# A change to a kernel

A Trainium2 kernel in raw Bass. Each change is traced through the code before it is run; then its result is given, and at the end why.

## The inputs

From the reference program:

~~~python
D_MODEL = 2048
BATCH = 1
SEQ = 256
DEPTH = 1
SSM_EXPAND = 2
D_INNER = SSM_EXPAND * D_MODEL
SSM_HEAD_DIM = 64
SSM_HEADS = D_INNER // SSM_HEAD_DIM
SSM_GROUPS = 8
SSM_STATE = 128
SSM_CONV = 4
SSM_CHUNK = 128
SSM_GN = SSM_GROUPS * SSM_STATE
SSM_CONV_DIM = D_INNER + 2 * SSM_GN
ATTN_HEADS = 32
ATTN_KV_HEADS = 4
ATTN_HEAD_DIM = 64
ATTN_GROUP = ATTN_HEADS // ATTN_KV_HEADS
ATTN_WIDTH = ATTN_HEADS * ATTN_HEAD_DIM
KV_WIDTH = ATTN_KV_HEADS * ATTN_HEAD_DIM
WINDOW = 128
N_BRANCH = 2
D_FF = 5632
FFN_CONV = 3
NORM_EPS = 1e-5
IN_SPLITS = (D_INNER, D_INNER + SSM_CONV_DIM, D_INNER + SSM_CONV_DIM + SSM_HEADS,
             D_INNER + SSM_CONV_DIM + SSM_HEADS + ATTN_WIDTH,
             D_INNER + SSM_CONV_DIM + SSM_HEADS + ATTN_WIDTH + KV_WIDTH,
             D_INNER + SSM_CONV_DIM + SSM_HEADS + ATTN_WIDTH + 2 * KV_WIDTH)
IN_PROJ_DIM = D_INNER + SSM_CONV_DIM + SSM_HEADS + ATTN_WIDTH + 2 * KV_WIDTH + N_BRANCH * D_MODEL
def setup_inputs(seed: int = 0) -> dict:
    key = jax.random.key(seed)
    ks = jax.random.split(key, 20)
    f32 = jnp.float32
    L = DEPTH
    def nrm(k, shape, scale):
        return jax.random.normal(k, shape, f32) * scale
    dt0 = jnp.exp(jax.random.uniform(ks[5], (L, SSM_HEADS), f32, np.log(1e-3), np.log(1e-1)))
    dt_bias = dt0 + jnp.log(-jnp.expm1(-dt0))
    return {
        'x': nrm(ks[0], (BATCH, SEQ, D_MODEL), 1.0),
        'attn_norm_w': 1.0 + nrm(ks[1], (L, D_MODEL), 0.02),
        'w_in': nrm(ks[2], (L, D_MODEL, IN_PROJ_DIM), D_MODEL ** -0.5),
        'ssm_conv_w': nrm(ks[3], (L, SSM_CONV, SSM_CONV_DIM), SSM_CONV ** -0.5),
        'ssm_conv_b': nrm(ks[4], (L, SSM_CONV_DIM), 0.02),
        'dt_bias': dt_bias,
        'a_log': jnp.log(jax.random.uniform(ks[6], (L, SSM_HEADS), f32, 1.0, 16.0)),
        'd_skip': 1.0 + nrm(ks[7], (L, SSM_HEADS), 0.02),
        'ssm_norm_w': 1.0 + nrm(ks[8], (L, D_INNER), 0.02),
        'attn_sinks': nrm(ks[9], (L, ATTN_HEADS), 0.5),
        'w_ssm_out': nrm(ks[10], (L, D_INNER, D_MODEL), D_INNER ** -0.5),
        'w_attn_out': nrm(ks[11], (L, ATTN_WIDTH, D_MODEL), ATTN_WIDTH ** -0.5),
        'w_o': nrm(ks[12], (L, D_MODEL, D_MODEL), D_MODEL ** -0.5),
        'ffn_norm_w': 1.0 + nrm(ks[13], (L, D_MODEL), 0.02),
        'w_ffn_in': nrm(ks[14], (L, D_MODEL, 2 * D_FF), D_MODEL ** -0.5),
        'ffn_conv_w': nrm(ks[15], (L, FFN_CONV, D_FF), FFN_CONV ** -0.5),
        'ffn_conv_b': nrm(ks[16], (L, D_FF), 0.02),
        'w_ffn_out': nrm(ks[17], (L, D_FF, D_MODEL), D_FF ** -0.5),
        'final_norm_w': 1.0 + nrm(ks[18], (D_MODEL,), 0.02),
    }
def setup_inputs(seed=0):
    import zlib
    import numpy as np
    out = dict(_drawn_inputs(seed))
    spreads = {}
    factors = {'attn_norm_w': 3.119,
     'ssm_conv_b': 3.874,
     'd_skip': 64.0,
     'ssm_norm_w': 5.382,
     'attn_sinks': 12.249,
     'ffn_norm_w': 3.886,
     'ffn_conv_b': 5.672,
     'final_norm_w': 8.07}
    for name, (base, spread) in spreads.items():
        noise = np.random.default_rng([zlib.crc32(name.encode()), seed]).standard_normal(out[name].shape)
        drawn = base * np.exp(spread * noise) if base else spread * noise
        out[name] = __import__('jax').numpy.asarray(drawn.astype(out[name].dtype))
    for name, factor in factors.items():
        out[name] = (out[name] * factor).astype(out[name].dtype)
    return out
~~~

## The kernel

This version passes the check below. Parts that the changes do not touch are left out, as marked.

~~~python
from contextlib import ExitStack
import concourse.bass as bass
from concourse import mybir
F32 = mybir.dt.float32
F32R = mybir.dt.float32r
ALU = mybir.AluOpType
ACT = mybir.ActivationFunctionType
AX = mybir.AxisListType
ds = bass.ds
P = 128
SEQ = 256
TT = SEQ // P
D = 2048
KD = D // P
DI = 4096
SH, HD = 64, 64
G, NS = 8, 128
HG = SH // G
GW = DI // G
# ... lines 20 to 22 left out
TAPS, FTAPS = 4, 3
EPS = 1e-5
BIG = 3.0e38
C_Z = 0
C_X = C_Z + DI
C_B = C_X + DI
C_C = C_B + G * NS
C_DT = C_C + G * NS
# ... lines 31 to 36 left out
W2 = 256
W5 = 512
U_DT = 0
U_KV = U_DT + 2
U_G, G_UN = U_KV + 8, 20
U_X, X_UN = U_G + G_UN * G, 16
U_Q, Q_UN = U_X + X_UN, 8
U_M, M_UN, M_IT = U_Q + Q_UN * (KVH - 1), 40, D // W5
U_O = U_M + M_UN * M_IT - 8
U_F, F_UN, F_IT = U_O + 32, 8, FF // W2
U_E, E_UN, E_IT = U_F + F_UN * F_IT, 2 * (FF // P) // 2, 2
UNITS = U_E + E_UN * E_IT
# ... lines 49 to 60 stand in the diff
_at = 0
for _n, _w in (("attn_norm", KD), ("ffn_norm", KD), ("conv_w", 48 * TAPS), ("conv_b", 48),
               ("ssm_norm", DI // P), ("ffn_conv_w", KF * FTAPS), ("ffn_conv_b", KF),
               ("dt_bias", 1), ("a_log", 1), ("d_skip", SH), ("sinks", AH)):
# ... lines 65 to 67 left out
def build(nc, x, params, w_in, w_ssm, w_attn, w_o, w_fi, w_fo, fnorm, out):
# ... lines 69 to 72 left out
    with ExitStack() as ctx:
        top = (nc.sbuf_base + 511) // 512 * 512
        end = nc.sbuf_usable_end
        def place(name, shape, at, dt=F32):
            size = 4
            for s in shape[1:]:
                size *= s
            assert at + size <= end, (name, at + size, end)
            return nc.alloc_sbuf_tensor_at(name, shape, dt, offset=at), (at + size + 31) // 32 * 32
# ... lines 82 to 87 left out
        ident, top = place("ident", [P, P], top)
# ... lines 89 to 93 left out
        rstd1, top = place("rstd1", [P, TT], top)
# ... lines 95 to 103 left out
        sgs, tail = place("sgs", [P, TT, W5], region + 112 * KB)
        sga, _ = place("sga", [P, TT, W5], tail)
# ... lines 106 to 119 left out
        dec, a = place("dec", [P, HG, 3, P], region + 32 * KB)
        cbm, a = place("cbm", [P, 3, P], a)
        ysum, a = place("ysum", [P, SEQ], a)
        act_rows, a = place("act_rows", [SH, SEQ], a)
# ... lines 124 to 130 stand in the diff
        assert a <= region + 80 * KB
        ysq, a = place("ysq", [P, 4, SEQ], region + 80 * KB)
        ktok, a = place("ktok", [P, TT, KVH, 2, HD], region + 80 * KB)
        dtw, a = place("dtw", [SH, 8, SEQ], a)
# ... lines 135 to 145 left out
        cum_rows = nc.dram_tensor("cum_rows", (G, HG * SEQ), F32, kind="Internal").ap()
# ... lines 147 to 154 left out
        sqo, a = place("sqo", [P, W5], a)
# ... lines 156 to 158 left out
        ps = ctx.enter_context(nc.psum_tensor("ps", [P, 8, 512], F32))
        A, B, M = 0, 2, 4
        def sem(name):
            return ctx.enter_context(nc.semaphore(name))
        raw_landed = [sem(f"raw_landed{i}") for i in range(SLOTS)]
        hi_ready, lo_ready, unit_used = sem("hi_ready"), sem("lo_ready"), sem("unit_used")
        pair_free = {A: sem("pair_a_free"), B: sem("pair_b_free")}
        x_landed = [[sem(f"x_landed{t}{j}") for j in range(2)] for t in range(TT)]
        h1_landed = [sem(f"h1_landed{t}") for t in range(TT)]
        par_landed, fw_landed = sem("par_landed"), sem("fw_landed")
        consts_ready, squares_done = sem("consts_ready"), sem("squares_done")
        mean_ready, rstd_ready = sem("mean_ready"), sem("rstd_ready")
        panel_added, rb_ready, rt_turned = sem("panel_added"), sem("rb_ready"), sem("rt_turned")
        norm_turned, uh_ready, u_ready = sem("norm_turned"), sem("uh_ready"), sem("u_ready")
        dt_abs, dt_exp, dt_done, dt_turned, dtt_ready = (sem("dt_abs"), sem("dt_exp"), sem("dt_done"),
                                                         sem("dt_turned"), sem("dtt_ready"))
        cum_done, acol_ready, cum_stored = sem("cum_done"), sem("acol_ready"), sem("cum_stored")
        k_turned, kdup_ready, k_cur, v_cur = sem("k_turned"), sem("kdup_ready"), sem("k_cur"), sem("v_cur")
        q_scaled = sem("q_scaled")
        scores_done, logits_done, max_ready = sem("scores_done"), sem("logits_done"), sem("max_ready")
# ... lines 179 to 185 stand in the diff
        y_summed, y_meaned, y_mean_ready, y_rstd = sem("y_summed"), sem("y_meaned"), sem("y_mean_ready"), sem("y_rstd")
        y_spread, y_rt, y_kept = sem("y_spread"), sem("y_rt"), sem("y_kept")
        ah_ready, al_ready = sem("ah_ready"), sem("al_ready")
        half_kept, cs_ready = sem("second_half_kept"), sem("cs_ready")
        sgs_ready, sga_ready = sem("sgs_ready"), sem("sga_ready")
        merged, m_turned, mh_ready, ml_ready = sem("merged"), sem("m_turned"), sem("mh_ready"), sem("ml_ready")
        gs_ready, fconv_first, fconv_done, gelu_ready = (
            sem("gs_ready"), sem("fconv_first"), sem("fconv_done"), sem("gelu_ready"))
        ht_ready, hh_ready, hl_ready = sem("ht_ready"), sem("hh_ready"), sem("hl_ready")
        tile0_done = sem("tile0_done")
        y_final, out_written = (sem("y_final_vector"), sem("y_final_scalar")), sem("out_written")
# ... lines 197 to 200 left out
        def _(sp):
# ... lines 202 to 210 left out
            def stream(s, d, name, k0, kt, c, w):
                load(s, d, wv[name][:, k0:k0 + kt, ds(c, w)], kt, w).then_inc(raw_landed[s % SLOTS], 16)
            def columns(s, d, name, c, k):
                for i in range(k // 4):
                    stream(s + i, d, name, 4 * i, 4, c, W2)
            def rows(s, d, name, c, k):
                for i in range(k // 2):
                    stream(s + i, d, name, 2 * i, 2, c, W5)
            for i in range(2):
# ... lines 220 to 222 left out
                stream(U_DT + i, 0, "in", 8 * i, 8, C_DT, P)
            rows(U_KV, 0, "in", C_K, KD)
            def group(g, d):
                for i in range(4):
# ... lines 227 to 235 stand in the diff
            group(0, 0)
            sp.wait_ge(acol_ready, 1)
            sp.dma_start(cum_rows.rearrange("g (h n) -> (g h) n", h=HG), act_rows[:]).then_inc(cum_stored, 16)
            group_end(0, 0)
            sp.wait_ge(cum_stored, 16)
            row_load(0)
            for g in range(1, G):
                group(g, g * G_UN)
                sp.wait_ge(rows_used, g)
                row_load(g)
                group_end(g, g * G_UN)
            columns(U_X, 0, "in", C_Q, KD)
            columns(U_X + 4, 0, "in", C_Q + W2, KD)
            rows(U_X + 8, 0, "in", C_GS, KD)
            with sp.Fori(1, KVH) as q:
                for j in range(2):
                    columns(U_Q + 4 * j, (q - 1) * Q_UN, "in", q * (2 * W2) + (C_Q + j * W2), KD)
            def merge_block(d, n):
                rows(U_M, d, "ssm", n, DI // P)
                rows(U_M + 16, d, "in", n + C_GA, KD)
                rows(U_M + 24, d, "attn", n, KD)
            with sp.Fori(0, M_IT - 1) as m:
                merge_block(m * M_UN, m * W5)
                rows(U_M + 32, m * M_UN, "in", m * W5 + (C_GS + W5), KD)
            merge_block((M_IT - 1) * M_UN, (M_IT - 1) * W5)
            rows(U_O, 0, "o", 0, KD)
# ... lines 262 to 264 left out
            for j in range(1, 4):
                rows(U_O + 8 * j, 0, "o", j * W5, KD)
            sp.dma_start(fw[:], fnorm.to_broadcast([P, D])).then_inc(fw_landed, 16)
            with sp.Fori(0, F_IT) as f:
                d = f * F_UN
                columns(U_F, d, "fi", f * W2, KD)
                columns(U_F + 4, d, "fi", f * W2 + FF, KD)
            with sp.Fori(0, E_IT) as e:
                for j in range(2):
                    rows(U_E + (KF // 2) * j, e * E_UN, "fo", e * (2 * W5) + j * W5, KF)
# ... lines 275 to 280 left out
        def _(po):
            po.memset(neghalf[:], -0.5)
            po.memset(inv_w[:], 1.0 / GW)
            po.memset(ident[:], 0.0)
# ... lines 285 to 291 left out
            po.affine_select(out=ident[:], in_=ident[:], compare_op=ALU.not_equal, fill=1.0,
# ... lines 293 to 322 left out
            def q_scaled_in(j, pair, n):
                po.wait_ge(pair_free[pair], n)
                q = qT[:, 2 * j:2 * j + 2, :]
                po.tensor_tensor(q, q, rt[:, None, :].to_broadcast([P, 2, SEQ]), ALU.mult).then_inc(q_scaled, 1)
# ... lines 327 to 342 left out
        def _(act):
            def hi_of(s, d):
                act.wait_ge(raw_landed[s % SLOTS], d * 4 + 16 * (s // SLOTS + 1))
                if s >= SLOTS:
                    act.wait_ge(unit_used, d + (s - SLOTS + 1))
                act.activation(hi[:, s % SLOTS, :], raw[:, s % SLOTS, :], ACT.Copy).then_inc(hi_ready, 1)
            def half_keep(pair, done):
                act.wait_ge(unit_used, done)
                act.activation(hb[:], ps[:, pair:pair + 2, SEQ:2 * SEQ], ACT.Copy).then_inc(half_kept, 1)
# ... lines 352 to 358 left out
            def norm_hi(name, base, panel):
                for k in range(4 * panel, 4 * panel + 4):
                    act.wait_ge(norm_turned, base + k + 1)
                    act.activation(uHL[:, k, 0, :], ps[:, M + k % 4, 0:SEQ], ACT.Identity,
                                   scale=pcol(name, k)).then_inc(uh_ready, 1)
# ... lines 364 to 372 left out
            act.wait_ge(unit_used, U_KV)
# ... lines 374 to 377 left out
            act.activation(dtw[:, 1, :], dtw[:, 1, :], ACT.Exp, scale=-1.0)
# ... lines 379 to 390 left out
            def att_turned(h, i):
                act.wait_ge(probs_turned, h * 4 + (i + 1))
                act.activation(pT[:, i % 2], ps[:, M + 2:M + 4, :].rearrange("p b n -> p (b n)")[:, 0:6 * P],
                               ACT.Copy).then_inc(pt_ready, 1)
            def att_keep(h, i):
                act.wait_ge(pv_done, h * 4 + (i + 1))
                act.activation(acts[:, ds(h * 4 + (NSM + i), 1), :].rearrange("p a n -> p (a n)"),
                               ps[:, M + 3, SEQ:2 * SEQ], ACT.Copy).then_inc(attn_out, 1)
            def att_side(h, u, older=True, newer=True):
                if u == 1 and older:
# ... lines 401 to 403 left out
                if u == 3:
                    if older:
# ... lines 406 to 409 left out
                if u == 5:
                    if older:
# ... lines 412 to 419 left out
            def conv_start(n, tiles):
                act.wait_ge(cs_ready, n)
                for i, (slot, ch) in enumerate(tiles):
                    act.activation(cv[:, slot, :], cs[:, i, :], ACT.Identity,
                                   scale=pcol("conv_w", ch * TAPS + (TAPS - 1)), bias=pcol("conv_b", ch)) \
                        .then_inc(conv_first, 1)
            def silu_conv(k):
                act.wait_ge(conv_done, k * 3 + 3)
# ... lines 428 to 435 stand in the diff
                for h in range(HG):
                    act.activation(dec[:, h, 2 * c, :], rows_b[:, h, c, :], ACT.Relu, scale=-1.0,
                                   bias=acol[:, c, ds(k * HG + h, 1)])
            def decays(k):
                act.drain()
                for c in (0, 2):
                    act.activation(dec[:, :, c, :], dec[:, :, c, :], ACT.Exp, scale=-1.0)
# ... lines 443 to 446 left out
                last.then_inc(decay_ready, 1)
            def rows_done(k):
                act.wait_ge(decay_ready, k + 1)
                act.sem_inc(rows_used, 1)
# ... lines 451 to 468 stand in the diff
                        conv_start(g * 3 + 2, ((0, g * 4), (1, g * 4 + 1)))
                    if u == 15:
                        conv_start(g * 3 + 3, ((2, g * 4 + 2), (3, g * 4 + 3)))
                    body(u)
            def ssd_side(k, u, at_squares=16):
                if u == 0:
                    drops(k, 0)
# ... lines 476 to 484 stand in the diff
                if u == 6:
                    rows_done(k)
                if u == at_squares:
                    y_squares(k)
            def keys_side(u):
                if u == 2:
                    act.wait_ge(unit_used, U_G)
                    act.wait_ge(rb_ready, 1)
                    for t in range(TT):
                        for i in range(2):
                            act.activation(ktok[:, t, :, i, :],
                                           ps[:, B + t, 0:KVH * HD].rearrange("p (h d) -> p h d", h=KVH), ACT.Copy, scale=rstd1[:, t:t + 1])
                        last = act.activation(vtok[:, t, :], ps[:, B + t, KVH * HD:2 * KVH * HD], ACT.Copy,
                                              scale=rstd1[:, t:t + 1])
                    last.then_inc(pair_free[B], 1)
                if u == 5:
                    act.wait_ge(k_turned, 1)
                    act.activation(kdup[:].rearrange("p (a h) n -> p a (h n)", a=2), ps[:, M + 2:M + 4, :],
                                   ACT.Copy, scale=HD ** -0.5).then_inc(kdup_ready, 1)
                if u == 13:
# ... lines 505 to 516 stand in the diff
                    act.activation(dst[:, t, :], ps[:, pair + t, :], ACT.Sigmoid,
# ... lines 518 to 528 stand in the diff
                    half_keep(B, U_X + 8)
                ssd_side(G - 1, u, 13)
            def q_second(h):
                act.wait_ge(pair_free[A], h + J_Q)
                half_keep(B, h * Q_UN + U_Q)
            def q_block(h, body, older=True):
                for u in range(Q_UN):
                    hi_of(U_Q + u, h * Q_UN)
                    if u == 2 and older:
                        q_second(h)
                    if u == 6:
                        act.wait_ge(pair_free[B], h + J_Q)
                        half_keep(A, h * Q_UN + (U_Q + 4))
                    body(u)
            def first_head(u):
                if u == 0:
                    gate(sgs, A, U_X + X_UN, sgs_ready)
                if u == 7:
                    act.wait_ge(y_kept, G)
                att_side(0, u, older=False)
            q_block(0, first_head, older=False)
# ... lines 550 to 554 left out
            with act.Fori(1, KVH - 1) as h:
# ... lines 556 to 565 left out
            for u in range(M_UN):
# ... lines 567 to 571 left out
                elif u < 11:
# ... lines 573 to 575 left out
                elif u == 11:
# ... lines 577 to 579 left out
                elif u < 14:
# ... lines 581 to 583 left out
            with act.Fori(1, M_IT - 1) as m:
# ... lines 585 to 588 left out
            def merged_hi(i):
                act.wait_ge(m_turned, i + 1)
                act.activation(mH[:, 4 * i:4 * i + 4, :], ps[:, M:M + 4, 0:SEQ],
# ... lines 592 to 621 left out
            def gate_start(f):
                act.wait_ge(gs_ready, f + 1)
                for i in range(2):
                    act.activation(gv[:, i, :], gs[:, i, :], ACT.Identity,
                                   scale=pcol("ffn_conv_w", f * (2 * FTAPS) + (i * FTAPS + FTAPS - 1)),
# ... lines 627 to 633 left out
            def gate_half(f):
                act.wait_ge(pair_free[B], f + J_OB)
                half_keep(A, f * F_UN + (U_F + 4))
            def value_half(f):
                act.wait_ge(pair_free[A], f + (J_OA + 1))
# ... lines 639 to 674 left out
            for t in range(TT):
                act.wait_ge(panel_added, 8 + t)
                act.drain()
                act.activation(sqo[:], h1[:, t, 3 * W5:D], ACT.Square, accum_out=ss[:, t, 3:4]).then_inc(squares_done, 1)
                act.wait_ge(rstd_ready, 3 + t)
                act.activation(yw[:, t, OUT_COLS[1]], yw[:, t, OUT_COLS[1]], ACT.Copy,
                               scale=rstd[:, t:t + 1]).then_inc(y_final[1], 1)
        @block.vector
        def _(ve):
# ... lines 684 to 687 left out
            def mean(n, t0=0, t1=TT):
                ve.tensor_reduce(ssum[:, t0:t1, None], ss[:, t0:t1, 0:n], op=ALU.add, axis=AX.X)
                ve.drain()
                ve.tensor_scalar(ssum[:, t0:t1], ssum[:, t0:t1], 1.0 / D, EPS, ALU.mult, ALU.add).then_inc(mean_ready, 1)
# ... lines 692 to 708 left out
            def halves(dst, pair, n):
                ve.wait_ge(half_kept, n)
                ve.tensor_tensor(dst, ps[:, pair:pair + 2, 0:SEQ], hb[:], ALU.add).then_inc(pair_free[pair], 1)
            def scaled(dst, pair, n):
                halves(dst, pair, n)
                ve.drain()
                return ve.tensor_tensor(dst, dst, rt[:, None, :].to_broadcast([P, 2, SEQ]), ALU.mult)
# ... lines 716 to 726 left out
            ve.tensor_tensor(W(0), ps[0:SH, A, 0:SEQ], hb[0:SH, 0], ALU.add).then_inc(pair_free[A], 1)
# ... lines 728 to 753 left out
            def dt_end():
                ve.scalar_tensor_tensor(out=W(5), in0=W(5), scalar=1.0, in1=W(3), op0=ALU.add, op1=ALU.mult)
                ve.drain()
                ve.scalar_tensor_tensor(out=W(0), in0=W(5), scalar=2.0, in1=W(2), op0=ALU.mult, op1=ALU.add)
                ve.drain()
                ve.tensor_scalar(W(6), W(0), dtw[:, 7, 0:1], -1.0, ALU.mult, ALU.mult).then_inc(dt_done, 1)
# ... lines 760 to 762 left out
            def dt_side(u):
# ... lines 764 to 771 left out
                if u == 8:
                    ve.wait_ge(dt_turned, 1)
                    ve.tensor_copy(dtt[:].rearrange("p a c n -> p (a c n)"), ps[:, M, 0:2 * TT * SH]).then_inc(dtt_ready, 1)
# ... lines 775 to 781 left out
            def att_logits(h, i):
                S = stat[:, i]
                ve.wait_ge(scores_done, h * 4 + (i + 1))
                for j in range(2):
                    last = ve.scalar_tensor_tensor(out=lg[:, i, j, :], in0=dist[:],
                                                   scalar=nslope[:, ds(h * HK + (2 * i + j), 1)],
                                                   in1=ps[:, M + j, 0:3 * P], op0=ALU.mult, op1=ALU.add)
# ... lines 789 to 797 left out
                ve.tensor_scalar(S[:, 1, :], S[:, 4, :], -1.0, None, ALU.mult)
                ve.tensor_tensor(pairs(S[:, 2, :]), sink, pairs(S[:, 4, :]), ALU.subtract).then_inc(max_ready, 1)
            def att_probs(h, i):
# ... lines 801 to 807 left out
                ve.tensor_tensor(lg[:, i, :, 0:P], lg[:, i, :, 0:P], r[:, :, 0:1].to_broadcast([P, 2, P]), ALU.mult)
                ve.tensor_tensor(lg[:, i, :, P:3 * P], lg[:, i, :, P:3 * P], r[:, :, 1:2].to_broadcast([P, 2, 2 * P]),
                                 ALU.mult).then_inc(probs_ready, 1)
            def att_first(h, u, older=True):
                if u in (0, 2) and older:
# ... lines 813 to 815 left out
            def att_side(h, u, older=True):
                if u == 0 and older:
# ... lines 818 to 820 left out
            def conv_scaled(pair, n):
                scaled(cs[:], pair, n).then_inc(cs_ready, 1)
            def conv_rest(n0, tiles):
                ve.wait_ge(conv_first, n0 + 2)
                for tap in range(TAPS - 1):
                    sh = TAPS - 1 - tap
                    for i, (slot, ch) in enumerate(tiles):
                        last = ve.scalar_tensor_tensor(out=cv[:, slot, sh:SEQ], in0=cs[:, i, 0:SEQ - sh],
                                                       scalar=pcol("conv_w", ch * TAPS + tap), in1=cv[:, slot, sh:SEQ],
                                                       op0=ALU.mult, op1=ALU.add)
# ... lines 831 to 845 stand in the diff
                        conv_rest(g * 6 + 2, ((0, g * 4), (1, g * 4 + 1)))
# ... lines 847 to 854 stand in the diff
                return t[:, :, None].to_broadcast([P, HG, HD])
            def ssd_inputs(k):
                ve.wait_ge(x_turned, k + 1)
                ve.tensor_tensor(cbm[:].rearrange("p a n -> p (a n)"), ps[:, M, 0:3 * P],
                                 masks[:].rearrange("p a n -> p (a n)"), ALU.mult)
                for c in range(TT):
                    ve.tensor_tensor(heads(xd[:, c, :]), heads(ps[:, M + 1 + c, :]), bc(dtt[:, 0, c, ds(k * HG, HG)]),
                                     ALU.mult)
            def ssd_blocks(k, half):
# ... lines 864 to 867 left out
                ve.tensor_tensor(d, d, m, ALU.mult).then_inc(g_ready, 1)
            def ssd_skip(k):
                ve.wait_ge(y_done, k + 1)
                for i in range(4):
                    o = (i % 2) * SEQ
                    last = ve.scalar_tensor_tensor(out=y[:, i, :], in0=sv[:, i, :], scalar=dch[:, ds(k * 4 + i, 1)],
# ... lines 874 to 881 stand in the diff
                    .then_inc(y_summed, 1)
            def ssd_mean(k):
                ve.wait_ge(y_meaned, k + 1)
                ve.tensor_scalar(ssum[:], ps[:, M + 3, SEQ:SEQ + TT], EPS, None, ALU.add).then_inc(y_mean_ready, 1)
# ... lines 886 to 888 left out
            def ssd_scale(k):
                ve.wait_ge(y_rt, k + 1)
                for i in range(4):
                    last = ve.scalar_tensor_tensor(out=acts[:, ds(k * 4 + i, 1), :].rearrange("p a n -> p (a n)"),
                                                   in0=y[:, i, :], scalar=pcol("ssm_norm", k * 4 + i),
                                                   in1=ps[:, M + 3, 0:SEQ], op0=ALU.mult, op1=ALU.mult)
                last.then_inc(y_kept, 1)
            STEPS = dict(inputs=5, low=8, high=9, skip=12, gate=13, sum=17, mean=19)
            def ssd_side(k, u, at=STEPS, older=True):
                if u == 0 and older:
                    ssd_spread(k - 1)
                if u == 3 and older:
                    ssd_scale(k - 1)
                if u == at["inputs"]:
                    ve.drain()
                    ssd_inputs(k)
                    ve.drain()
                if u == at["low"]:
                    ssd_blocks(k, 0)
                if u == at["high"]:
                    ssd_blocks(k, 1)
                if u == at["skip"]:
                    ssd_skip(k)
                    ve.drain()
                if u == at["gate"]:
                    ssd_gate(k)
                if u == at["sum"]:
# ... lines 916 to 932 stand in the diff
                if u == 10:
                    halves(qT[:, 2:4, :], B, H_X + 2)
            ssd_spread(G - 1)
            def q_first(h, u):
# ... lines 937 to 946 left out
            for u in range(Q_UN):
                att_first(0, u, older=False)
                lo_of(U_Q + u, 0)
                if u == 1:
                    ssd_scale(G - 1)
                q_first(0, u)
                att_side(0, u, older=False)
            with ve.Fori(1, KVH - 1) as h:
# ... lines 955 to 963 left out
            def merge_ssm(m, d, u):
                if u == 18:
                    ve.wait_ge(unit_used, d + (U_M + 16))
                    ve.wait_ge(sgs_ready, m * TT + TT)
                    ve.tensor_tensor(mraw[:, :, ds(m * W5, W5)], ps[:, A:A + 2, :], sgs[:], ALU.mult) \
                        .then_inc(pair_free[A], 1)
            def merge_attn(m, done):
                ve.wait_ge(unit_used, done)
                ve.wait_ge(sga_ready, m * TT + TT)
                ve.tensor_tensor(sga[:], ps[:, A:A + 2, :], sga[:], ALU.mult).then_inc(pair_free[A], 1)
                ve.drain()
                ve.tensor_tensor(mraw[:, :, ds(m * W5, W5)], mraw[:, :, ds(m * W5, W5)], sga[:], ALU.add) \
                    .then_inc(merged, 1)
            for u in range(M_UN):
                if u < 8:
                    att_first(KVH - 1, u)
                elif u == 8:
                    att_probs(KVH - 1, 2)
                elif u == 10:
# ... lines 983 to 987 left out
                elif u == 8:
# ... lines 989 to 996 left out
            with ve.Fori(1, M_IT - 1) as m:
# ... lines 998 to 1002 left out
            def merged_lo(i):
                ve.wait_ge(mh_ready, i + 1)
                ve.tensor_tensor(mL[:, 4 * i:4 * i + 4, :], ps[:, M:M + 4, 0:SEQ],
# ... lines 1006 to 1018 left out
            def add_panel(done, pair, j):
                ve.wait_ge(unit_used, done)
                cols = slice(j * W5, (j + 1) * W5)
                ve.tensor_tensor(h1[:, :, cols], h1[:, :, cols], ps[:, pair:pair + 2, :], ALU.add).then_inc(panel_added, 1)
# ... lines 1023 to 1041 left out
            def gate_scaled(f):
                scaled(gs[:], A, f * 2 + (H_F + 1)).then_inc(gs_ready, 1)
# ... lines 1044 to 1054 left out
            def h_of(f):
# ... lines 1056 to 1058 left out
                ve.tensor_tensor(ht[:], ht[:], gv[:], ALU.mult).then_inc(ht_ready, 1)
# ... lines 1060 to 1103 left out
            for t in range(TT):
                if t == 0:
                    ve.wait_ge(tile0_done, 1)
                else:
                    ve.wait_ge(unit_used, UNITS)
# ... lines 1109 to 1114 left out
                ve.tensor_scalar(yw[:, t, OUT_COLS[0]], yw[:, t, OUT_COLS[0]], rstd[:, t:t + 1], None,
                                 ALU.mult).then_inc(y_final[0], 1)
        @block.tensor
        def _(pe):
# ... lines 1119 to 1122 left out
            def columns(s, d, pair, k, kt0, kt, w=W2, before=None, after=None):
                pe.wait_ge(lo_ready, d + (s + 1))
                sl = s % SLOTS
                v = [t[:, sl, :].rearrange("p (k n) -> p k n", n=w) for t in (hi, lo)]
                for i in range(kt):
                    kk = kt0 + i
                    if before:
                        before(kk)
                    for c in range(w // P):
                        w_hi, w_lo = [t[:, i, c * P:(c + 1) * P] for t in v]
                        pe.matmul(ps[:, pair + c, :], w_hi, uHL[:, kk].rearrange("p a n -> p (a n)"),
                                  start=kk == 0, stop=False)
                        last = pe.matmul(ps[:, pair + c, 0:SEQ], w_lo, uHL[:, kk, 0, :], start=False, stop=kk == k - 1)
                    if i == kt - 1:
                        last.then_inc(unit_used, 1)
                    if after:
                        after(kk)
            def rows(s, d, pair, xs, k, kt0, tiles=range(TT)):
                pe.wait_ge(lo_ready, d + (s + 1))
                sl = s % SLOTS
                v = [t[:, sl, :].rearrange("p (k n) -> p k n", n=W5) for t in (hi, lo)]
                for i in range(2):
                    kk = kt0 + i
                    for t in tiles:
                        last = passes(ps[:, pair + t, :], [a[:, kk, t * P:(t + 1) * P] for a in xs],
                                      [w[:, i, :] for w in v], kk == 0, kk == k - 1)
                if TT - 1 in tiles:
                    last.then_inc(unit_used, 1)
                return last
            def job(pair, n):
                pe.wait_ge(pair_free[pair], n)
            U = (uHL[:, :, 0, :], uHL[:, :, 1, :])
# ... lines 1155 to 1181 left out
            for i in range(2):
                columns(U_DT + i, 0, A, KD, 8 * i, 8, w=P, before=lambda kk: pe.wait_ge(u_ready, kk + 1),
                        after=lambda kk: turn_first(kk + 4))
# ... lines 1185 to 1195 left out
            def turn_keys():
                pe.wait_ge(pair_free[B], 1)
                for h in range(KVH):
                    for t in range(TT):
                        o = (h % 2) * SEQ + t * P
                        src = ktok[:, t, h].rearrange("p a d -> p (a d)")
                        last = pe.transpose(ps[:, M + 2 + h // 2, o:o + P], src, ident[:])
                last.then_inc(k_turned, 1)
            def cumulate():
                pe.wait_ge(dtt_ready, 1)
                ad = [dtt[:, 1, c, :] for c in range(TT)]
                for i, (w, c) in enumerate(((triu, 0), (triu, 1), (strict[:], 0))):
                    pe.matmul(ps[:, M + 1, i * SH:(i + 1) * SH], w, ad[c], start=True, stop=True)
                for c in range(TT):
                    last = pe.matmul(ps[0:SH, M + 1, SEQ + c * P:SEQ + (c + 1) * P], ad[c], triu, start=True, stop=True)
                last.then_inc(cum_done, 1)
            def first_head(h):
                return isinstance(h, int) and h == 0
            def scores(h, i):
# ... lines 1215 to 1220 left out
                for blk, cols, keys in ((0, slice(0, P), slice(0, P)), (1, slice(P, 3 * P), slice(0, SEQ))):
                    for j in range(2):
                        r = slice(j * HD, j * HD + HD)
                        last = pe.matmul(ps[:, M + j, cols], qT[r, i, blk * P:(blk + 1) * P], kcur[r, keys],
                                         start=True, stop=True)
                last.then_inc(scores_done, 1)
            def turn_probs(h, i):
# ... lines 1228 to 1230 left out
                else:
                    pe.wait_ge(y_kept, G)
                for j in range(2):
                    for c in range(3):
                        o = (3 * j + c) * P
                        last = pe.transpose(ps[:, M + 2 + o // 512, o % 512:o % 512 + P],
                                            lg[:, i, j, c * P:(c + 1) * P], ident[:])
                last.then_inc(probs_turned, 1)
            def values(h, i):
# ... lines 1240 to 1242 left out
                for j in range(2):
                    r = slice(j * HD, j * HD + HD)
                    p = pT[:, i % 2, j * 3 * P:(j + 1) * 3 * P]
                    pe.matmul(ps[r, M + 3, SEQ:2 * SEQ], vcur[:, 0, :], p[:, 0:SEQ], start=True, stop=False)
                    last = pe.matmul(ps[r, M + 3, SEQ + P:2 * SEQ], vcur[:, 1, :], p[:, SEQ:3 * P], start=False, stop=True)
                last.then_inc(pv_done, 1)
            def att_before(h, u, older=True):
                if u == 0:
                    if older:
                        values(h - 1, 2)
                    scores(h, 0)
                if u == 1 and older:
                    turn_probs(h - 1, 3)
                if u == 2:
                    if older:
# ... lines 1258 to 1267 left out
                    values(h, 1)
                    scores(h, 3)
                if u == 7:
                    turn_probs(h, 2)
# ... lines 1272 to 1278 stand in the diff
                    for i in range(4):
                        last = pe.transpose(ps[:, M + 1 + c, i * P:(i + 1) * P], sv[:, i, c * P:(c + 1) * P], ident[:])
                last.then_inc(x_turned, 1)
            def y_of(k):
                for i in range(4):
                    if i % 2 == 0:
                        pe.wait_ge(g_ready, k * 2 + (1 + i // 2))
                    for j in range(2):
                        h, r = 2 * i + j, slice(j * HD, (j + 1) * HD)
                        out, c = ps[r, M + 1 + i // 2, (i % 2) * SEQ:(i % 2 + 1) * SEQ], slice(h * HD, (h + 1) * HD)
# ... lines 1289 to 1294 stand in the diff
                    last = pe.matmul(ps[:, M + 3, SEQ + t:SEQ + t + 1], ysum[:, t * P:(t + 1) * P], inv_w[:, 0:1],
                                     start=True, stop=True)
                last.then_inc(y_meaned, 1)
            def turn_root(k):
                pe.wait_ge(y_spread, k + 1)
                for t in range(TT):
                    last = pe.transpose(ps[:, M + 3, t * P:(t + 1) * P], rb[:, t, :], ident[:])
                last.then_inc(y_rt, 1)
            def ssd_after(k, u, older=True, at=(2, 9, 16)):
                if u == 0 and older:
                    turn_root(k - 1)
                if u == at[0]:
# ... lines 1307 to 1312 stand in the diff
                if u == 1:
                    turn_keys()
                if u == 5:
# ... lines 1316 to 1340 stand in the diff
                columns(s + u, d, pair, KD, 4 * u, 4)
            def eighth(s, d, u, pair, xs=U, k=KD):
                rows(s + u, d, pair, xs, k, 2 * u)
            for u in range(X_UN):
                if u < 8:
                    quarter(U_X + u - u % 4, 0, u % 4, (A, B)[u // 4], J_X)
                else:
                    if u == 8:
                        job(A, J_X + 1)
                    eighth(U_X + 8, 0, u - 8, A)
                ssd_after(G - 1, u, at=(2, 8, 13))
                if u == X_UN - 1:
                    turn_root(G - 1)
            for u in range(Q_UN):
                att_before(0, u, older=False)
# ... lines 1356 to 1358 left out
            with pe.Fori(1, KVH - 1) as h:
# ... lines 1360 to 1363 left out
            def merge(d, m, u, first=False):
                if u == 0:
                    job(A, m * 2 + J_M)
                if u == 16 and first:
                    job(B, J_M)
                elif u == 16:
                    pe.wait_ge(sgs_ready, m * TT + TT)
                if u == 24:
                    job(A, m * 2 + (J_M + 1))
# ... lines 1373 to 1376 left out
                elif u < 24:
                    eighth(U_M + 16, d, u - 16, B)
                elif u < 32:
# ... lines 1380 to 1382 left out
            for u in range(M_UN):
                if u < 16:
                    if u < 8:
                        att_before(KVH - 1, u)
                    elif u == 8:
                        values(KVH - 1, 2)
                    elif u == 10:
                        turn_probs(KVH - 1, 3)
                    elif u == 11:
                        values(KVH - 1, 3)
                    pe.wait_ge(al_ready, u // 2 + 1)
                elif 24 <= u < 32:
                    pe.wait_ge(al_ready, (u - 24) // 2 + 9)
                merge(0, 0, u, first=True)
            with pe.Fori(1, M_IT - 1) as m:
                for u in range(M_UN):
                    merge(m * M_UN, m, u)
            def turn_merged(i):
# ... lines 1401 to 1403 left out
                for k in range(4 * i, 4 * i + 4):
                    for t in range(TT):
                        last = pe.transpose(ps[:, M + k % 4, t * P:(t + 1) * P], mraw[:, t, k * P:(k + 1) * P], ident[:])
# ... lines 1407 to 1492 left out
~~~

## The check

Each version is built for the chip and then run in the instruction-level simulator with its race detector on. The run must end, and the outputs must be finite and agree with the reference within bounds. A version can fail by a data race, a semaphore race, a deadlock, NaN or inf, wrong values, a read of memory that it has not written, or a refusal by the build. The simulator fills memory that was never written with NaN and refuses most reads of bytes that still belong to an earlier tile. The race detector takes semaphore waits and drains, with what follows from them, as order. Queue order serves between TensorE's matmuls and transposes, except in the row-tile case below; on another engine it does not order a compute instruction's write after an earlier compute instruction's read, whatever the distance. It also counts as data races, when nothing orders them, two engines on one PSUM bank and 32-partition quadrant, reads included; two matmuls from different row tiles of one tiling mode into one bank and quadrant; and two Pool instructions in which different Q7 cores both read or both write the same 16 partitions, the cores being counted from each operand's start partition. A wait on an engine's compute instruction covers its earlier compute instructions. Most reads of SBUF or PSUM bytes last written under another tensor's name are refused, padding included.

## Change 1, to the kernel above

~~~diff
--- before.py
+++ after.py
@@ -49,12 +49,12 @@
 KF = FF // P
 OUT_COLS = slice(0, 5 * D // 8), slice(5 * D // 8, D)
 J_G = 1
-J_X = J_G + 5 * G // 2
+J_X = J_G + 2 * G
 J_Q = J_X + 1
 J_M = J_Q + KVH - 1
 J_OA, J_OB = J_M + 2 * M_IT, J_M
 H_G = 1
-H_X = H_G + 5 * G
+H_X = H_G + 3 * G
 H_Q = H_X + 2
 H_F = H_Q + 2 * (KVH - 1)
 PC = {}
@@ -124,7 +124,7 @@
         assert a <= region + 48 * KB
         cv, a = place("cv", [P, 6, SEQ], region + 48 * KB)
         sv, a = place("sv", [P, 6, SEQ], a)
-        szb, a = place("szb", [P, 4, SEQ], a)
+        szb, a = place("szb", [P, TT, GW], a)
         xd, a = place("xd", [P, TT, GW], a)
         rows_b, a = place("rows_b", [P, HG, TT, P], a)
         y, a = place("y", [P, 4, SEQ], a)
@@ -179,7 +179,7 @@
         exps_done, probs_ready, probs_turned, pt_ready = (sem("exps_done"), sem("probs_ready"),
                                                           sem("probs_turned"), sem("pt_ready"))
         pv_done, attn_out = sem("pv_done"), sem("attn_out")
-        sv_ready, z_scaled, rows_landed, rows_used = sem("sv_ready"), sem("z_scaled"), sem("rows_landed"), sem("rows_used")
+        sv_ready, z_turned, rows_landed, rows_used = sem("sv_ready"), sem("z_turned"), sem("rows_landed"), sem("rows_used")
         conv_first, conv_done, sz_ready = sem("conv_first"), sem("conv_done"), sem("sz_ready")
         decay_ready, x_turned, g_ready = sem("decay_ready"), sem("x_turned"), sem("g_ready")
         y_done, y_skipped, y_gated, y_squared = sem("y_done"), sem("y_skipped"), sem("y_gated"), sem("y_squared")
@@ -227,9 +227,8 @@
                     stream(U_G + i, d, "in", 8 * (i % 2), 8, g * NS + (C_B, C_C)[i // 2], P)
                 columns(U_G + 4, d, "in", g * GW + C_X, KD)
                 columns(U_G + 8, d, "in", g * GW + (C_X + W2), KD)
-                columns(U_G + 12, d, "in", g * GW + C_Z, KD)
             def group_end(g, d):
-                columns(U_G + 16, d, "in", g * GW + (C_Z + W2), KD)
+                rows(U_G + 12, d, "in", g * GW + C_Z, KD)
             def row_load(g):
                 sp.dma_start(rows_b[:].rearrange("p h c n -> p (h c n)"),
                              cum_rows[g:g + 1, :].to_broadcast([P, HG * SEQ])).then_inc(rows_landed, 16)
@@ -428,8 +427,11 @@
                 act.activation(sv[:].rearrange("p a n -> p (a n)"), cv[:].rearrange("p a n -> p (a n)"),
                                ACT.Silu).then_inc(sv_ready, 1)
             def silu_gate(k):
-                act.wait_ge(z_scaled, k * 2 + 2)
-                act.activation(szb[:], szb[:], ACT.Silu).then_inc(sz_ready, 1)
+                act.wait_ge(unit_used, k * G_UN + (U_G + G_UN))
+                for t in range(TT):
+                    last = act.activation(szb[:, t, :], ps[:, B + t, :], ACT.Silu, scale=rstd1[:, t:t + 1])
+                last.then_inc(pair_free[B], 1)
+                last = act.sem_inc(sz_ready, 1)
             def drops(k, c):
                 if c == 0:
                     act.wait_ge(rows_landed, k * 16 + 16)
@@ -451,18 +453,17 @@
             def y_squares(k):
                 act.wait_ge(y_gated, k + 1)
                 act.activation(ysq[:], y[:], ACT.Square).then_inc(y_squared, 1)
-            def group(g, odd, it, body):
-                def release(q):
-                    act.wait_ge(pair_free[(A, B)[(5 * odd + q) % 2]], it * 5 + ((5 * odd + q) // 2 + J_G + 1))
-                def second(q, done):
-                    release(q - 1)
-                    half_keep((A, B)[(5 * odd + q) % 2], done)
+            def group(g, body):
                 for u in range(G_UN):
                     hi_of(U_G + u, g * G_UN)
-                    if u == 2 and not (isinstance(g, int) and g == 0):
-                        second(-1, g * G_UN + U_G)
-                    if u in (6, 10, 14, 18):
-                        second(u // 4 - 1, g * G_UN + (U_G + u // 4 * 4))
+                    if u == 6:
+                        half_keep(A, g * G_UN + (U_G + 4))
+                    if u == 10:
+                        act.wait_ge(pair_free[A], g * 2 + (J_G + 1))
+                        half_keep(B, g * G_UN + (U_G + 8))
+                    if u == 14:
+                        act.wait_ge(pair_free[B], g * 2 + (J_G + 1))
+                        half_keep(A, g * G_UN + (U_G + 12))
                     if u == 7:
                         conv_start(g * 3 + 1, ((4, g + 32), (5, g + 40)))
                     if u == 11:
@@ -476,9 +477,8 @@
                 if u == 1:
                     drops(k, 1)
                 if u == 2:
+                    silu_gate(k)
                     silu_conv(k)
-                if u == 4:
-                    silu_gate(k)
                 if u == 5:
                     decays(k)
                     cross_decays(k)
@@ -505,12 +505,9 @@
                     act.wait_ge(cum_done, 1)
                     act.activation(acol[:].rearrange("p a n -> p (a n)"), ps[:, M + 1, 0:3 * SH], ACT.Copy)
                     act.activation(act_rows[:], ps[0:SH, M + 1, SEQ:2 * SEQ], ACT.Copy).then_inc(acol_ready, 1)
-            group(0, 0, 0, keys_side)
-            group(1, 1, 0, lambda u: ssd_side(0, u))
-            with act.Fori(1, G // 2) as it:
-                for odd in range(2):
-                    g = it * 2 + odd
-                    group(g, odd, it, lambda u: ssd_side(g - 1, u))
+            group(0, keys_side)
+            with act.Fori(1, G) as g:
+                group(g, lambda u: ssd_side(g - 1, u))
             def gate(dst, pair, done, ready):
                 act.wait_ge(unit_used, done)
                 for t in range(TT):
@@ -518,11 +515,7 @@
                                    scale=rstd1[:, t:t + 1]).then_inc(ready, 1)
             for u in range(X_UN):
                 hi_of(U_X + u, 0)
-                if u == 2:
-                    act.wait_ge(pair_free[A], J_X)
-                    half_keep(B, U_X)
                 if u == 6:
-                    act.wait_ge(pair_free[B], J_X)
                     half_keep(A, U_X + 4)
                 if u == 10:
                     act.wait_ge(pair_free[A], J_X + 1)
@@ -831,15 +824,11 @@
                         if tap == TAPS - 2 and i == 1:
                             last.then_inc(conv_done, 1)
                     ve.drain()
-            def gate_scaled_z(g, odd, it, j):
-                scaled(szb[:, 2 * j:2 * j + 2, :], (A, B)[(5 * odd + 3 + j) % 2], g * 5 + (H_G + 4 + j)).then_inc(z_scaled, 1)
-            def group(g, odd, it, body):
+            def group(g, body):
                 for u in range(G_UN):
                     lo_of(U_G + u, g * G_UN)
-                    if u == 2 and not (isinstance(g, int) and g == 0):
-                        gate_scaled_z(g - 1, 1 - odd, it, 1)
                     if u in (6, 10, 14):
-                        conv_scaled((A, B)[(5 * odd + u // 4 - 1) % 2], g * 5 + (H_G + u // 4))
+                        conv_scaled(B if u == 10 else A, g * 3 + (H_G + u // 4))
                     if u == 7:
                         conv_rest(g * 6, ((4, g + 32), (5, g + 40)))
                     if u == 11:
@@ -847,8 +836,6 @@
                     if u == 15:
                         conv_rest(g * 6 + 4, ((2, g * 4 + 2), (3, g * 4 + 3)))
                     body(u)
-                    if u == 18:
-                        gate_scaled_z(g, odd, it, 0)
             def heads(t):
                 return t.rearrange("p (h d) -> p h d", h=HG)
             def bc(t):
@@ -874,8 +861,11 @@
                                                    in1=ps[:, M + 1 + i // 2, o:o + SEQ], op0=ALU.mult, op1=ALU.add)
                 last.then_inc(y_skipped, 1)
             def ssd_gate(k):
-                ve.wait_ge(sz_ready, k + 1)
-                ve.tensor_tensor(y[:], y[:], szb[:], ALU.mult).then_inc(y_gated, 1)
+                ve.wait_ge(z_turned, k + 1)
+                for i in range(2):
+                    out = y[:, 2 * i:2 * i + 2, :].rearrange("p a n -> p (a n)")
+                    last = ve.tensor_tensor(out, ps[:, (M, M + 3)[i], :], out, ALU.mult)
+                last.then_inc(y_gated, 1)
             def ssd_sum(k):
                 ve.wait_ge(y_squared, k + 1)
                 ve.tensor_reduce(ysum[:, :, None], ysq[:].rearrange("p i n -> p n i"), op=ALU.add, axis=AX.X) \
@@ -916,17 +906,13 @@
                     ssd_sum(k)
                 if u == at["mean"]:
                     ssd_mean(k)
-            group(0, 0, 0, dt_side)
-            group(1, 1, 0, lambda u: ssd_side(0, u, older=False))
-            with ve.Fori(1, G // 2) as it:
-                for odd in range(2):
-                    g = it * 2 + odd
-                    group(g, odd, it, lambda u: ssd_side(g - 1, u))
+            group(0, dt_side)
+            group(1, lambda u: ssd_side(0, u, older=False))
+            with ve.Fori(2, G) as g:
+                group(g, lambda u: ssd_side(g - 1, u))
             LAST_STEPS = dict(inputs=5, low=7, high=8, skip=11, gate=12, sum=13, mean=15)
             for u in range(X_UN):
                 lo_of(U_X + u, 0)
-                if u == 2:
-                    gate_scaled_z(G - 1, 1, 0, 1)
                 ssd_side(G - 1, u, LAST_STEPS)
                 if u == 6:
                     halves(qT[:, 0:2, :], A, H_X + 1)
@@ -1272,7 +1258,7 @@
             def turn_x(k, first=False):
                 pe.wait_ge(sv_ready, k + 1)
                 if not first:
-                    pe.wait_ge(y_skipped, k)
+                    pe.wait_ge(y_gated, k)
                 pe.matmul(ps[:, M, 0:2 * P], sv[:, 4, 0:P], sv[:, 5, :], start=True, stop=True)
                 pe.matmul(ps[:, M, 2 * P:3 * P], sv[:, 4, P:SEQ], sv[:, 5, P:SEQ], start=True, stop=True)
                 for c in range(TT):
@@ -1289,6 +1275,13 @@
                         pe.matmul(out, xd[:, 0, c], dec[:, h, 0:2, :].rearrange("p c n -> p (c n)"), start=True, stop=False)
                         last = pe.matmul(out[:, P:SEQ], xd[:, 1, c], dec[:, h, 2, :], start=False, stop=True)
                 last.then_inc(y_done, 1)
+            def turn_z(k):
+                pe.wait_ge(sz_ready, k + 1)
+                for i in range(4):
+                    for t in range(TT):
+                        o = (i % 2) * SEQ + t * P
+                        last = pe.transpose(ps[:, (M, M + 3)[i // 2], o:o + P], szb[:, t, i * P:(i + 1) * P], ident[:])
+                last.then_inc(z_turned, 1)
             def mean_y(k):
                 pe.wait_ge(y_summed, k + 1)
                 for t in range(TT):
@@ -1307,6 +1300,7 @@
                     turn_x(k, not older)
                 if u == at[1]:
                     y_of(k)
+                    turn_z(k)
                 if u == at[2]:
                     mean_y(k)
             def keys_after(u):
@@ -1316,25 +1310,29 @@
                     turn_dt()
                 if u == 9:
                     cumulate()
-            def group(g, odd, it, after):
+            def group(g, after):
                 for u in range(G_UN):
-                    q = 5 * odd + u // 4
-                    pair = (A, B)[q % 2]
-                    if u % 4 == 0:
-                        job(pair, it * 5 + (q // 2 + J_G))
+                    if u == 0:
+                        job(A, g * 2 + J_G)
+                    if u == 4:
+                        job(B, g * 2 + J_G)
+                    if u == 8:
+                        job(A, g * 2 + (J_G + 1))
+                    if u == 12:
+                        job(B, g * 2 + (J_G + 1))
                     if u < 4:
-                        columns(U_G + u, g * G_UN, pair + u // 2, KD, 8 * (u % 2), 8, w=P)
+                        columns(U_G + u, g * G_UN, A + u // 2, KD, 8 * (u % 2), 8, w=P)
+                    elif u < 12:
+                        columns(U_G + u, g * G_UN, (A, B, A)[u // 4], KD, 4 * (u % 4), 4)
                     else:
-                        columns(U_G + u, g * G_UN, pair, KD, 4 * (u % 4), 4)
+                        rows(U_G + u, g * G_UN, B, U, KD, 2 * (u - 12))
                     after(u)
-            group(0, 0, 0, keys_after)
+            group(0, keys_after)
             pe.wait_ge(kdup_ready, 1)
             pe.wait_ge(acol_ready, 1)
-            group(1, 1, 0, lambda u: ssd_after(0, u, older=False))
-            with pe.Fori(1, G // 2) as it:
-                for odd in range(2):
-                    g = it * 2 + odd
-                    group(g, odd, it, lambda u: ssd_after(g - 1, u))
+            group(1, lambda u: ssd_after(0, u, older=False))
+            with pe.Fori(2, G) as g:
+                group(g, lambda u: ssd_after(g - 1, u))
             def quarter(s, d, u, pair, n):
                 if u == 0:
                     job(pair, n)
~~~

### Trace

1. The diff, in order.
- Constants: `J_X` becomes 1+2·8 = 17, `H_X` becomes 1+3·8 = 25.
- `szb` becomes `[P, TT, GW]`, 2·512 = 1024 floats per partition.
- `z_scaled` is renamed `z_turned`.
- Sync: `group` loses `columns(U_G + 12, ...)`; `group_end` issues `rows(U_G + 12, ...)`.
- ACT: `silu_gate` reads banks B and B+1 (2, 3), writes `szb`, frees B, then raises `sz_ready` by `sem_inc`. `group` has new half_keep waits; `silu_gate` moves from u==4 to u==2; the unroll by parity goes; two X waits go.
- Vector: `gate_scaled_z` goes; `conv_scaled` is renumbered; `ssd_gate` reads PSUM banks M and M+3; loops are rewritten.
- PE: `turn_x` waits on `y_gated`; `turn_z` is new, into banks M and M+3; `group` jobs are rewritten, with `rows` into B.

2. Constants and `szb` size. `szb` was 4·256 = 1024 floats and is 2·512 = 1024: no growth. Units per group: 4 (B/C) + 4 + 4 (x) + 8 (z, `rows` gives KD/2 = 8) = 20 = `G_UN`. The unit numbering holds.

3. Do the pair counts match? In group g, PE takes A at 2g+1, B at 2g+1, A at 2g+2, B at 2g+2. Before group 0, A has 1 (the dt add). `keys_side(2)` gives B its 1. Vector at u=6 makes A 2g+2, at u=10 makes B 2g+2, at u=14 makes A 2g+3. `silu_gate(g)` in group g+1 makes B 2g+3. For g=0, 3 and 7 the A values are 1,2,3 / 7,8,9 / 15,16,17; the last is J_X = 17. The counts close.

4. Is `hb` overwritten early? At u=10 ACT waits A ≥ 2g+2 and at u=14 B ≥ 2g+2, each the vector read that used `hb` just before. At u=6 there is no explicit wait, but `half_keep` waits unit_used ≥ 20g + U_G + 4, and PE issued those units behind `job(A, 2g+1)`, which is the previous group's last `hb` read. In the X part at u=6, unit_used ≥ U_X+4 lies behind PE's `job(A, 17)` in the same way. Closed. `half_kept` rises 3 per group; vector waits 3g+2, 3g+3, 3g+4 with H_G=1 and u//4 = 1, 2, 3. Consistent.

5. `sz_ready` is raised by `act.sem_inc`, a sequencer operation, and the Trainium skill's PSUM page says such an increment is no completion signal. Does `turn_z` then read `szb` too early? `turn_z(k)` runs at PE u=9 of group k+1, after `job(B, 2(k+1)+1)` at u=4. That value of `pair_free[B]` comes from `last.then_inc(pair_free[B], 1)`, attached to the second Silu of `silu_gate(k)`, and a wait on it covers the first. For k=7, `quarter` takes B at u=4 with 17, before u=8. The read is ordered by `pair_free[B]`.

6. Banks M and M+3 under `turn_z`. Vector reads M (`cbm`) in `ssd_inputs`, before g_ready; PE waits g_ready in `y_of` before `turn_z`. For k ≥ 1, M+3 was last read by `ssd_scale(k-1)` at vector u=3, in front of the g_ready increments on the same queue. `turn_x(k)` waits `y_gated` ≥ k, so M is free again; `mean_y` into M+3 waits y_summed, which follows y_gated. `ssd_gate` takes one PSUM and one SBUF input, which is legal. Closed.

7. Sync order in group 0. What does sync issue before it first waits on ACT? `group(0, 0)` now issues `stream(U_G + i)` for 4 units, `columns(U_G + 4)` for 4 and `columns(U_G + 8)` for 4: units U_G+0 to U_G+11. Next comes `sp.wait_ge(acol_ready, 1)`. Only afterwards, behind the `cum_rows` store, does `group_end(0, 0)` issue U_G+12 to U_G+19.

8. Who raises `acol_ready`? Only ACT, in `keys_side` at `if u == 13`: `act.activation(act_rows[:], ...).then_inc(acol_ready, 1)`. ACT's `group` runs `hi_of(U_G + u, ...)` first for each u and `body(u)` last, so that instruction stands behind `hi_of(U_G + 12)` and `hi_of(U_G + 13)` on the one ACT queue.

9. Does `hi_of(U_G + 12)` need the unissued load? It has `act.wait_ge(raw_landed[s % SLOTS], d * 4 + 16 * (s // SLOTS + 1))`. The term d·4 means 16 per SLOTS = 4 units. U_G = 10, so s = 22: slot 2, wait for 16·6 = 96. Slot 2 units issued so far are 2, 6, 10, 14, 18: 5·16 = 80. Unit 22 is U_G+12, issued only by `group_end`. ACT stays at 80 < 96.

10. Could `acol_ready` be met otherwise? `cum_done` from PE `cumulate` at u=9 arrives, since units through 21 flow. It does not help: the ACT instruction that uses it is behind the blocked wait. Sync waits on ACT, and ACT waits for a load that sync issues later. In the old code `group` also issued U_G+12 to +15, so ACT reached u=13; the removed `columns(U_G + 12, ...)` was what allowed that.

11. Middle and last groups: sync for g=1 waits rows_used ≥ 1 after 12 units, and ACT raises it at u=6, within the issued units. These would flow; only group 0 fails.

12. Weighing. The counters, `hb`, `szb` and the banks close. The cycle in group 0 holds on every schedule: sync at `acol_ready` ≥ 1, ACT at `raw_landed[2]` ≥ 96, then vector and PE starved of hi and lo. The forecast is a hang before any output is written.

Verdict before the run: it deadlocks (chance of passing: 3 in 100).

### Result

The version deadlocked.

~~~text
DeadlockException: Deadlock detected!
simulate(): machine quiescent with 45 timeline(s) still parked — deadlock:
  core 0 I-1529: parked on SemWait { wait: SyncWait { sync_type: semaphore, id: 165, ant_name: Some("y_mean_ready"), wait_mode: sem_ge_reg, wait_value: None, wait_reg: Some("Pool_tmp_1526") }, receive_overhead_ns: 35 }
  core 0 I-163: parked on SemWait { wait: SyncWait { sync_type: semaphore, id: 133, ant_name: Some("acol_ready"), wait_mode: sem_ge_imm, wait_value: Some(1), wait_reg: None }, receive_overhead_ns: 0 }
  core 0 I-1711: parked on SemWait { wait: SyncWait { sync_type: semaphore, id: 102, ant_name: Some("raw_landed2"), wait_mode: sem_ge_imm, wait_value: Some(96), wait_reg: None }, receive_overhead_ns: 4 }
  core 0 I-3826: parked on SemWait { wait: SyncWait { sync_type: semaphore, id: 104, ant_name: Some("hi_ready"), wait_mode: sem_ge_imm, wait_value: Some(23), wait_reg: None }, receive_overhead_ns: 7 }
  core 0 I-6156: parked on SemWait { wait: SyncWait { sync_type: semaphore, id: 105, ant_name: Some("lo_ready"), wait_mode: sem_ge_imm, wait_value: Some(23), wait_reg: None }, receive_overhead_ns: 29 }
[cut]
~~~

## Trying a fix

Steps 7 to 10 found this fault: the lines parked on `acol_ready` (1) and `raw_landed2` (96) are their cycle; `hi_ready` and `lo_ready` at 23 follow from it. The message is cut. Sync must issue U_G+12 and U_G+13 before it waits; moving `group_end(0, 0)` changes no compute engine's order.

~~~diff
--- before.py
+++ after.py
@@ -234,7 +234,7 @@
                              cum_rows[g:g + 1, :].to_broadcast([P, HG * SEQ])).then_inc(rows_landed, 16)
             group(0, 0)
+            group_end(0, 0)
             sp.wait_ge(acol_ready, 1)
             sp.dma_start(cum_rows.rearrange("g (h n) -> (g h) n", h=HG), act_rows[:]).then_inc(cum_stored, 16)
-            group_end(0, 0)
             sp.wait_ge(cum_stored, 16)
             row_load(0)
~~~

Unit 22 now gives slot 2 its sixth load, 96, so ACT reaches u == 13 and raises `acol_ready`. Loads of the last four units need only slots that vector has consumed, likely through `lo_ready`. The store still follows `acol_ready`, and `row_load(0)` still follows `cum_stored`. No count or space changes. Groups 1 to 7 need only units 0 to 6 for `rows_used`. The remaining risk is a race in the new gate path that the hang hid. Chance of passing: 88 in 100.

The patched version passed the check.

The run confirms that the hang is gone and that the new gate path passes the check in all groups; the patched version was not run on a chip. The patch cures the fault. It gives up issuing the `cum_rows` store ahead of group 0's z loads. "Sync must issue" is too strong: moving `if u == 13` in `keys_side` to 11, behind `cumulate` at u = 9, would break the cycle too by the printed lines; that was not run. The slot argument guesses at the left-out `load`.

## Why change 1 failed

The rule is in the code: each queue runs its waits in order, so a load issued behind a wait cannot be what lets that wait be met. Before the change, `group` itself issued the first four z units ahead of the wait. A chip would hang too, since the increment that each wait needs stands behind the other wait; the Trainium skill's page on debugging hangs names unsatisfiable semaphore waits as a cause.

The trace in hindsight. Steps 7 to 9 decided it, and the message bears them out, as it does step 12's starved queues. The later groups of step 11 were not reached in the failing version; in the patched version they ran and passed. Step 5's doubt, the `sem_inc` on `sz_ready`, is not settled by the deadlock; the patched version keeps that line, and the wait on `pair_free[B]` in front of `turn_z` covers the writes to `szb`. Steps 3, 4 and 6 concern lines that the patched version shares, and rest on the printed counts, waits and queue order. The value 4 for `SLOTS` was inferred from `d * 4`; the message's wait on slot 2 agrees with it.

To carry over. When a change moves loads behind a wait on the issuing queue, count which load the consumer queue must receive before it reaches the instruction that raises that wait's semaphore, in every trip, since one trip may have a wait of its own, as group 0 has here.
